# A change to a kernel

A Trainium2 kernel in raw Bass. Each change is traced through the code before it is run; then its result is given, and at the end why.

## The inputs

From the reference program:

~~~python
D_MODEL = 1024
BATCH = 1
SEQ = 128
DEPTH = 1
DEC_BATCH = 1
DEC_SEQ = 512
PAST_LEN = 128
GRID_W = 64
POOL_WIDTH = 512
POOL_GROUPS = 4
POOL_GROUP_DIM = POOL_WIDTH // POOL_GROUPS
POOL_WINDOWS = (2, 4, 8, 16)
N_RET_HEADS = 4
RET_DK = 128
RET_DV = 256
RET_QK_WIDTH = N_RET_HEADS * RET_DK
RET_V_WIDTH = N_RET_HEADS * RET_DV
IN_WIDTH = POOL_WIDTH + 2 * RET_QK_WIDTH + 2 * RET_V_WIDTH
RET_CHUNK = 128
N_BRANCHES = 2
N_EXPERTS = 16
EXPERT_FF = 2816
EC_CAPACITY_FACTOR = 2
ROPE_BASE = 10000.0
EPS = 1e-6
kernel_name = "hybrid_pool_retention_ec_moe_diffusion_step"
_drawn_inputs = setup_inputs
def setup_inputs(seed: int = 0) -> dict:
    key = jax.random.key(seed)
    ks = jax.random.split(key, 26)
    f32 = jnp.float32
    nrm = lambda k, shape, s: jax.random.normal(k, shape, f32) * s
    gamma0 = 1.0 - 2.0 ** (-5.0 - np.arange(N_RET_HEADS, dtype=np.float32))
    decay_init = jnp.asarray(np.log(-np.log(gamma0)).astype(np.float32))
    return {
        "x_prompt": nrm(ks[0], (BATCH, SEQ, D_MODEL), 1.0),
        "x_sample": nrm(ks[1], (DEC_BATCH, DEC_SEQ, D_MODEL), 1.0),
        "c": nrm(ks[2], (DEC_BATCH, D_MODEL), 1.0),
        "state_ret": nrm(ks[3], (DEC_BATCH, DEPTH, 2, N_RET_HEADS, RET_DK, RET_DV), 1.0),
        "c_ctx": nrm(ks[4], (D_MODEL,), 1.0),
        "w_ada": nrm(ks[5], (DEPTH, D_MODEL, 6 * D_MODEL), 0.5 * D_MODEL ** -0.5),
        "b_ada": nrm(ks[6], (DEPTH, 6 * D_MODEL), 0.02),
        "norm1_g": 1.0 + nrm(ks[7], (DEPTH, D_MODEL), 0.02),
        "w_in": nrm(ks[8], (DEPTH, D_MODEL, IN_WIDTH), D_MODEL ** -0.5),
        "w_pool": nrm(ks[9], (DEPTH, POOL_GROUPS, POOL_GROUP_DIM, POOL_GROUP_DIM), POOL_GROUP_DIM ** -0.5),
        "pool_scale": 1.0 + nrm(ks[10], (DEPTH, POOL_WIDTH), 0.02),
        "w_pool_out": nrm(ks[11], (DEPTH, POOL_WIDTH, D_MODEL), POOL_WIDTH ** -0.5),
        "ret_decay": decay_init[None, None, :] + nrm(ks[12], (DEPTH, 2, N_RET_HEADS), 0.05),
        "ret_gn_g": 1.0 + nrm(ks[13], (DEPTH, RET_V_WIDTH), 0.02),
        "w_ret_out": nrm(ks[14], (DEPTH, RET_V_WIDTH, D_MODEL), RET_V_WIDTH ** -0.5),
        "w_branch_gate": nrm(ks[15], (DEPTH, D_MODEL, N_BRANCHES * D_MODEL), D_MODEL ** -0.5),
        "b_branch_gate": nrm(ks[16], (DEPTH, N_BRANCHES * D_MODEL), 0.02),
        "w_out": nrm(ks[17], (DEPTH, D_MODEL, D_MODEL), D_MODEL ** -0.5),
        "norm2_g": 1.0 + nrm(ks[18], (DEPTH, D_MODEL), 0.02),
        "w_router": nrm(ks[19], (DEPTH, D_MODEL, N_EXPERTS), D_MODEL ** -0.5),
        "w_exp_gate": nrm(ks[20], (DEPTH, N_EXPERTS, D_MODEL, EXPERT_FF), D_MODEL ** -0.5),
        "w_exp_up": nrm(ks[21], (DEPTH, N_EXPERTS, D_MODEL, EXPERT_FF), D_MODEL ** -0.5),
        "w_exp_down": nrm(ks[22], (DEPTH, N_EXPERTS, EXPERT_FF, D_MODEL), EXPERT_FF ** -0.5),
        "final_norm_g": 1.0 + nrm(ks[23], (D_MODEL,), 0.02),
    }
def setup_inputs(seed=0):
    import zlib
    import numpy as np
    out = dict(_drawn_inputs(seed))
    spreads = {}
    factors = {'pool_scale': 8.0,
     'ret_gn_g': 8.0,
     'b_branch_gate': 8.0,
     'norm2_g': 8.0,
     'final_norm_g': 2.907}
    for name, (base, spread) in spreads.items():
        noise = np.random.default_rng([zlib.crc32(name.encode()), seed]).standard_normal(out[name].shape)
        drawn = base * np.exp(spread * noise) if base else spread * noise
        out[name] = __import__('jax').numpy.asarray(drawn.astype(out[name].dtype))
    for name, factor in factors.items():
        out[name] = (out[name] * factor).astype(out[name].dtype)
    return out
~~~

## The kernel

This version passes the check below. Parts that the changes do not touch are left out, as marked.

~~~python
import numpy as np
import concourse.bass as bass
from concourse import mybir
from contextlib import ExitStack
F32 = mybir.dt.float32
F32R = mybir.dt.float32r
I32 = mybir.dt.int32
U32 = mybir.dt.uint32
ALU = mybir.AluOpType
ACT = mybir.ActivationFunctionType
AX = mybir.AxisListType
P = 128
D = 1024
KT = D // P
L_S, L_P = 512, 128
NS = L_S // P
NT = NS + 1
T = L_S + L_P
# ... lines 19 to 23 left out
DV = 256
NE = 16
FF = 2816
C_S, C_P = 2 * L_S // NE, 2 * L_P // NE
CAP = C_S + C_P
GRID_W = 64
EPS = 1e-6
WB = 2048
# ... lines 32 to 50 stand in the diff
    i = np.arange(P, dtype=np.float32)
    t = np.zeros((P, C_END), np.float32)
    t[:, C_ID:C_ID + P] = np.eye(P, dtype=np.float32)
# ... lines 54 to 63 left out
    row, col = (tok // GRID_W).astype(np.float32), (tok % GRID_W).astype(np.float32)
# ... lines 65 to 93 left out
        for lt in range(NT + 1):
# ... lines 95 to 113 left out
        for lt in range(NT):
# ... lines 115 to 125 left out
    for lt in range(NT):
# ... lines 127 to 132 left out
        self.at = {u: i for i, (u, _) in enumerate(units)}
# ... lines 134 to 152 left out
def build(nc, x_prompt, x_sample, c, state_ret, c_ctx, w_ada, b_ada, norm1_g, w_in, w_pool, pool_scale,
# ... lines 154 to 156 left out
    with ctx:
        base = 16512
        def at(name, offset, shape, dt=F32):
            return nc.alloc_sbuf_tensor_at(name, shape, dt, offset=base + offset)
        A, X, CC, RT, HT, M0 = 0, 45056, 65536, 116736, 141312, 174080
# ... lines 162 to 203 left out
        kpow = misc("kpow", [P, 2])
        edge = misc("edge", [P, 4, 16])
        mv = misc("mv", [P, NT, 2])
        small = misc("small", [P, 64])
        wr_sb = misc("wr_sb", [P, KT, NE])
        wp_sb = misc("wp_sb", [P, 4, P])
        dead = place[0]
# ... lines 211 to 220 left out
        assert base + place[0] <= 229344, place[0]
        pool_a = at("pool_a", dead, [P, 2, 544])
        gtmp = at("gtmp", dead + 4352, [P, 2, HALF])
        rtmp = at("rtmp", dead + 6912, [P, 2, HALF])
        g1_b = at("g1_b", dead + 9472, [P, 2, D])
        gs2_b = at("gs2_b", dead + 17664, [P, 2, D])
# ... lines 227 to 256 stand in the diff
        y_sq = at("y_sq", CC + 20480, [P, D])
        bank = [ctx.enter_context(nc.psum_tensor(f"bank{i}", [P, 512], F32)) for i in range(8)]
        ada_ps = bank[7]
        h2_dram = nc.dram_tensor("h2_scratch", (T, D), F32, kind="Internal").ap()
        acc_dram = nc.dram_tensor("acc_scratch", (T, D), F32, kind="Internal").ap()
        ada_dram = nc.dram_tensor("ada_scratch", (96, P), F32, kind="Internal").ap()
        def sem(name):
            return ctx.enter_context(nc.semaphore(name))
        s_x = [sem(f"s_x{i}") for i in range(NT)]
        s_cond, s_const, s_decay, s_s0 = sem("s_cond"), sem("s_const"), sem("s_decay"), [sem("s_s0a"), sem("s_s0b")]
        s_pow = sem("s_pow")
# ... lines 268 to 280 left out
        s_kdec, s_qdec = sem("s_kdec"), sem("s_qdec")
        s_state, s_outst, s_stdma = sem("s_state"), sem("s_outst"), sem("s_stdma")
        s_mv, s_osq, s_on = sem("s_mv"), sem("s_osq"), sem("s_on")
        s_adar, s_adaw, s_bc = sem("s_adar"), sem("s_adaw"), sem("s_bc")
        s_gsil, s_gmul, s_ghi, s_glo = sem("s_gsil"), sem("s_gmul"), sem("s_ghi"), sem("s_glo")
        acc_read["state"], acc_read["product"] = s_state, s_gmul
        s_pool, s_pooled = sem("s_pool"), sem("s_pooled")
        s_x2in = [sem(f"s_x2in{i}") for i in range(NT)]
        s_mixfree = sem("s_mixfree")
        dve_step, act_step = sem("dve_step"), sem("act_step")
        s_sh2, s_lg, s_lgt, s_lg_rows = sem("s_sh2"), sem("s_lg"), sem("s_lgt"), sem("s_lg_rows")
# ... lines 292 to 302 stand in the diff
            return x_sample[0, lt * P:(lt + 1) * P, :] if lt < NS else x_prompt[0]
        def w_source(b):
            kind, i = b
            col = {"ada": 0, "u": 0, "q": 512, "k": 1024, "v": 1536, "g": 2560, "sr": D, "ro": 0, "sp": 0, "wo": 0}
            mat = {"ada": w_ada, "sr": w_branch_gate, "sp": w_branch_gate, "ro": w_ret_out, "wo": w_out}
# ... lines 308 to 310 left out
            o = col[kind] + 256 * i
            return m[0, :, o:o + 256].rearrange("(k p) f -> p k f", p=P), 256
        def wait_raw_free(eng, n):
            before = n - RAW_T
            if 0 <= before < WHOLE:
# ... lines 316 to 325 stand in the diff
                                   b_branch_gate[0], b_ada[0])):
                n = v.shape[0] // P
                if first <= i < last:
                    eng.dma_start(vec_rows[row:row + n, :], v.rearrange("(k p) -> k p", p=P)).then_inc(s_cond, 16)
                row += n
            assert row == N_VEC
        @block.sync
        def _(sp):
            sp.dma_start(ident[:], tables[:, C_ID:C_ID + P]).then_inc(s_cond, 16)
            load_vectors(sp, 0, 4)
            for n, b in enumerate(BLOCKS):
                wait_raw_free(sp, n)
                src, width = w_source(b)
                sp.dma_start(raw_t[:, n % RAW_T, :].rearrange("p (k f) -> p k f", f=width), src)\
# ... lines 340 to 359 stand in the diff
            for lt in range(NT):
                sp.wait_ge(s_y, lt + 1)
                dst = y_sample[0, lt * P:(lt + 1) * P, :] if lt < NS else y_prompt[0]
                sp.dma_start(dst, y_tile[:, lt, :]).then_inc(s_out, 16)
            sp.wait_ge(s_out, 16 * NT)
            sp.wait_ge(s_stdma, 16 * 2 * H)
        @block.gpsimd
        def _(pool):
# ... lines 368 to 476 left out
            for y in range(24, 40):
                ct, f = divmod(y - 24, 2)
                pool.wait_ge(s_ghi, y + 1)
                nc.gpsimd.tensor_tensor(act_lo[:, ct, f * HALF:(f + 1) * HALF], rtmp[:, y % 2, :],
                                        act_hi[:, ct, f * HALF:(f + 1) * HALF].bitcast(F32), ALU.subtract).then_inc(s_glo, 1)
# ... lines 482 to 484 left out
            for lt in range(NT):
                pool.wait_ge(s_h2, lt + 1)
                pool.dma_start(acc_dram[lt * P:(lt + 1) * P, :], x2[:, lt, :]).then_inc(s_acc, 16)
                pool.dma_start(h2_dram[lt * P:(lt + 1) * P, :], h2[:, lt % 3, :]).then_inc(s_h2w[lt], 16)
            pool.wait_ge(s_acc, 16 * NT)
# ... lines 490 to 496 stand in the diff
                               ada_row(5, cnd).to_broadcast([n, 8, P])).then_inc(s_g2, 16)
            def hold():
                nc.gpsimd.tensor_tensor(small[:, 62:64], kpow[:], kpow[:], ALU.add).then_inc(s_hold, 1)
            def gather():
                pool.indirect_dma_start(x_rows[:], None, h2_dram, bass.IndirectOffsetOnAxis(idx_gather[:, 0:1], 0))\
                    .then_inc(e_gath, 16)
            def scatter():
                pool.indirect_dma_start(acc_dram, bass.IndirectOffsetOnAxis(idx_scatter[:, 0:1], 0), out_rows[:], None,
                                        compute_op=ALU.add).then_inc(s_acc, 16)
            pool.wait_ge(e_idx, 1)
            hold()
            gather()
# ... lines 509 to 520 stand in the diff
            with pool.Fori(0, NE - 1) as e:
                expert(e, False)
            expert(NE - 1, True)
        def qk_t(s, tr):
# ... lines 525 to 527 left out
            dst = (q_t if kind == "q" else k_t)[:, 2 * i:2 * i + 2, lt * P:(lt + 1) * P]
            nc.scalar.activation(dst, src[:, 0:256].rearrange("p (a b) -> p a b", a=2), ACT.Copy)\
# ... lines 530 to 537 left out
        def _(act):
# ... lines 539 to 651 left out
            for m in range(32, 52):
# ... lines 653 to 667 left out
                for cc in range(4 if kind == "po" else 2):
                    for f in range(2):
# ... lines 670 to 683 left out
                        elif kind in ("sr", "sp"):
# ... lines 685 to 688 left out
                            dst, b0 = (mix, 8) if kind == "sr" else (sig_p, 0)
                            nc.scalar.activation(dst[:, ct, span], src, ACT.Sigmoid, bias=bbg[:, b0 + ct:b0 + ct + 1])\
                              .then_inc(acc_read["act"], 1)
                        elif kind == "po":
# ... lines 693 to 695 left out
                            nc.scalar.activation(act_hi[:, ct, span], rtmp[:, z % 2, :], ACT.Copy).then_inc(s_ghi, 1)
            for m in range(52, 56):
                split(m + 1)
            for lt in range(NT):
                act.wait_ge(s_x2, 3 * NT + lt + 1)
# ... lines 701 to 710 stand in the diff
                        act.wait_ge(s_lg, lt - 1)
# ... lines 712 to 750 stand in the diff
            for lt in range(NT):
                act.wait_ge(s_fin[lt], 16)
                tick(nc.scalar.activation(y_sq[:], y_tile[:, lt, :], ACT.Square, accum_out=small[:, lt:lt + 1]))
            act.wait_ge(s_rstd, 2 + NT + 1)
            nc.scalar.activation(small[:, 16:21], small[:, 8:13], ACT.Sqrt).then_inc(s_sqrt, 1)
        @block.vector
        def _(dve):
            steps = [0]
            def tick(ins):
# ... lines 760 to 916 left out
            for m in range(32, 52):
# ... lines 918 to 932 left out
                for cc in range(4 if kind == "po" else 2):
                    for f in range(2):
# ... lines 935 to 954 left out
                        elif kind == "po":
# ... lines 956 to 962 left out
                            nc.vector.tensor_tensor(rtmp[:, z % 2, :], src, sig_p[:, ct, span], ALU.mult)\
                              .then_inc(acc_read["dve"], 1)
                            dve.wait_ge(acc_read["dve"], DVE_READ[kind, i, cc, f])
                            nc.vector.tensor_tensor(rtmp[:, z % 2, :], rtmp[:, z % 2, :], mix[:, ct, span], ALU.add)\
                              .then_inc(s_gmul, 1)
# ... lines 968 to 974 stand in the diff
                cs = slice(i * 256, (i + 1) * 256)
                src = acc(("wo", i, lt))[:, 0:256]
# ... lines 977 to 981 left out
                nc.vector.tensor_tensor(tmp, src, g1_b[:, cnd, cs], ALU.mult).then_inc(acc_read["dve"], 1)
# ... lines 983 to 988 left out
            def second_norm(lt):
# ... lines 990 to 999 left out
                nc.vector.tensor_tensor(h2[:, lt % 3, :], h2[:, lt % 3, :], sh2_b[cnd][:], ALU.add).then_inc(s_h2, 1)
# ... lines 1001 to 1006 left out
                    if i == 3 and lt >= 1:
                        mean_square(lt - 1)
# ... lines 1009 to 1024 stand in the diff
            tick(nc.vector.reduce_max(small[:, 48:48 + NT], aff[:], AX.X))
            nc.vector.tensor_tensor(aff[:], aff[:], small[:, 48:48 + NT].unsqueeze(2).to_broadcast([P, NT, NE]),
                                    ALU.subtract).then_inc(s_rmax, 1)
            dve.wait_ge(s_rexp, 1)
            tick(nc.vector.reduce_sum(small[:, 48:48 + NT], aff[:], AX.X))
            tick(nc.vector.reciprocal(small[:, 40:40 + NT], small[:, 48:48 + NT]))
            nc.vector.tensor_tensor(aff[:], aff[:], small[:, 40:40 + NT].unsqueeze(2).to_broadcast([P, NT, NE]),
                                    ALU.mult).then_inc(s_aff, 1)
            dve.wait_ge(tr_read["act"], TR_READ_AF)
            for lo, n, cap, c0 in ((0, L_S, C_S, 0), (L_S, L_P, C_P, C_S)):
                src = 0
                for r in range(cap // 8):
# ... lines 1037 to 1040 left out
                    if r + 1 < cap // 8:
                        tick(nc.vector.match_replace(out=aff_t[:, 1 - src, lo:lo + n], in_to_replace=top_v[:, o],
                                                     in_values=cur, imm_value=-1.0))
                        src = 1 - src
            dve.wait_ge(s_top, CAP // 8)
            tick(nc.vector.tensor_copy(top_f[:], top_i[:]))
            nc.vector.tensor_scalar(top_f[:, C_S:CAP], top_f[:, C_S:CAP], float(L_S), None, ALU.add).then_inc(s_top, 1)
            src = tr(("ix", 0, 0))
            nc.vector.tensor_copy(idx_all[:], src[0:CAP, 0:NE]).then_inc(s_idx, 1)
            dve.wait_ge(s_idx, 1)
            nc.vector.tensor_copy(idx_gather[:], idx_all[:, 0:1]).then_inc(e_idx, 1)
# ... lines 1052 to 1104 stand in the diff
            dve.wait_ge(s_fg, 16)
            dve.wait_ge(act_step, 2 * NT)
            nc.vector.tensor_scalar(small[:, 8:13], small[:, 0:NT], 1.0 / D, EPS, ALU.mult, ALU.add).then_inc(s_rstd, 1)
            dve.wait_ge(s_sqrt, 1 + NT + 1)
            tick(nc.vector.reciprocal(small[:, 24:29], small[:, 16:21]))
            for lt in range(NT):
                nc.vector.scalar_tensor_tensor(out=y_tile[:, lt, :], in0=y_tile[:, lt, :], scalar=small[:, 24 + lt:25 + lt],
                                               in1=fg_b[:], op0=ALU.mult, op1=ALU.mult).then_inc(s_y, 1)
        @block.tensor
        def _(pe):
            mm = nc.tensor.matmul
# ... lines 1116 to 1125 left out
            def transpose(dst, src):
                n = src.shape[0]
                return nc.tensor.transpose(dst, src, ident[0:n, 0:n])
            def ada(b):
                n = INDEX["ada", b]
                pe.wait_ge(w_lo_done, n - WHOLE + 1)
                wh = wt_hi[:, n % SPLIT_T, :].rearrange("p (k f) -> p k f", k=KT)
                wl = wt_lo[:, n % SPLIT_T, :].rearrange("p (k f) -> p k f", k=KT)
                pairs = [pr for k in range(KT) for pr in ((sc_hi[:, :, k], wh[:, k, :]), (sc_lo[:, :, k], wh[:, k, :]),
# ... lines 1135 to 1138 left out
            def ada_channels(b):
                pe.wait_ge(acc_read["act"], ACT_READ["ada", b, 0])
                for j in range(2):
                    c0 = 2 * (2 * b + j)
                    ins = transpose(ada_ps[:, c0:c0 + 2], ada_row_sb[b >= 8][:, b % 2, j * P:(j + 1) * P])
                if b in (7, 23):
                    ins.then_inc(ada_done, 1)
            def three(out, pairs, count):
                i = 0
                for a, b in pairs:
                    ins = mm(out, a, b, start=i == 0, stop=i == count - 1)
                    i += 1
                return ins
            def by_tokens(b, hi, lo, after=None):
# ... lines 1153 to 1156 left out
                for lt in range(NT):
# ... lines 1158 to 1163 left out
                    pairs = [pr for k in range(KT) for pr in ((hi[:, k, sl], wh[:, k, :]), (lo[:, k, sl], wh[:, k, :]),
# ... lines 1165 to 1169 left out
            def by_channels(b, hi, lo, kts, width):
                m = INDEX[b]
                pe.wait_ge(w_lo_done, m - WHOLE + 1)
                wh = wt_hi[:, m % SPLIT_T, :].rearrange("p (k f) -> p k f", k=kts)
                wl = wt_lo[:, m % SPLIT_T, :].rearrange("p (k f) -> p k f", k=kts)
                for cc in range(width // P):
                    cs = slice(cc * P, (cc + 1) * P)
                    for f in range(2):
                        o = acc(b + (cc, f))[:, 0:HALF]
                        fs = slice(f * HALF, (f + 1) * HALF)
                        pairs = [pr for k in range(kts) for pr in (
# ... lines 1181 to 1185 left out
            for b in range(WHOLE):
# ... lines 1187 to 1189 left out
                for k in range(KT):
                    ins = mm(o, scond[:, :, k], w[:, k, :], start=k == 0, stop=k == KT - 1)
                ins.then_inc(acc_full, 1)
# ... lines 1193 to 1195 left out
            def h_transpose(lt):
                pe.wait_ge(s_xn, lt + 1)
                for i in range(2):
                    o = tr(("h", lt, i))
                    for a in range(4):
                        k = 4 * i + a
                        ins = transpose(o[:, a * P:(a + 1) * P], xn[:, lt % 2, k * P:(k + 1) * P])
                    ins.then_inc(tr_full, 1)
            h_transpose(0)
            def qk_transpose(s):
                kind, i = QKV[s // NT]
                lt = s % NT
                pe.wait_ge(s_rope, s + 1)
                o = tr(("t", kind, i, lt))
                for a in range(2):
                    src = q_rope[:, s % 2, a * P:(a + 1) * P] if kind == "q" else k_n[:, lt, i * 256 + a * P:i * 256 + (a + 1) * P]
                    ins = transpose(o[:, a * P:(a + 1) * P], src)
                ins.then_inc(tr_full, 1)
# ... lines 1214 to 1222 left out
            def on_transpose(h):
                for lt in range(NT):
                    pe.wait_ge(s_on, NT * h + lt + 1)
                    o = tr(("on", h, lt))
                    for a in range(2):
                        ins = transpose(o[:, a * P:(a + 1) * P], o_raw[:, lt, a * P:(a + 1) * P])
# ... lines 1229 to 1233 left out
            for h in range(H):
# ... lines 1235 to 1242 left out
                for lt in range(NT + 1):
# ... lines 1244 to 1246 left out
                    if lt:
# ... lines 1248 to 1251 left out
                        if t < NS:
                            mm(o, qf[:, t, :], s0[:, h % 2, 0, :] if t == 0 else states[:, t - 1, :], start=False, stop=False)
                            ins = mm(o, qb[:, t, :], s0[:, h % 2, 1, :] if t == 3 else states[:, 3 + 2 - t, :],
# ... lines 1255 to 1262 left out
            for m in range(32, 52):
# ... lines 1264 to 1276 left out
                hi, lo = {"ro": (ret_hi, ret_lo), "po": (py_hi, py_lo)}.get(kind, (act_hi, act_lo))
# ... lines 1278 to 1285 left out
            def h2_transpose(lt):
                pe.wait_ge(s_h2, lt + 1)
                for i in range(2):
                    o = tr(("h2", lt, i))
                    for a in range(4):
# ... lines 1291 to 1297 stand in the diff
            pe.wait_ge(s_const, 16 * N_CONST)
            for lt in range(NT):
                if lt + 1 < NT:
                    h2_transpose(lt + 1)
                pe.wait_ge(tr_read["act"], TR_READ_H2[lt])
                for k in range(KT):
                    ins = mm(bank[lt][0:NE, 0:P], wr_sb[:, k, :], h2_t[:, lt % 2, k * P:(k + 1) * P],
                             start=k == 0, stop=k == KT - 1)
                ins.then_inc(s_lg, 1)
            pe.wait_ge(s_lgt, NT)
            for lt in range(NT):
                ins = transpose(bank[7][:, lt * NE:(lt + 1) * NE], lg_t[:, lt * P:(lt + 1) * P])
            ins.then_inc(s_lg, 1)
            pe.wait_ge(s_aff, 1)
            for i, tiles in ((0, range(NS)), (1, (NS,))):
                o = tr(("af", i, 0))
                for lt in tiles:
                    ins = transpose(o[0:NE, (lt % NS) * P:(lt % NS + 1) * P], aff[:, lt, :])
                ins.then_inc(tr_full, 1)
# ... lines 1317 to 1377 stand in the diff
    out, n = {}, 0
    for u, e in units:
# ... lines 1380 to 1416 left out
~~~

## The check

Each version is built for the chip and then run in the instruction-level simulator with its race detector on. The run must end, and the outputs must be finite and agree with the reference within bounds. A version can fail by a data race, a semaphore race, a deadlock, NaN or inf, wrong values, a read of memory that it has not written, or a refusal by the build. The simulator fills memory that was never written with NaN and refuses most reads of bytes that still belong to an earlier tile.

## Change 1, to the kernel above

~~~diff
--- before.py
+++ after.py
@@ -32,19 +32,12 @@
 RAW_T = 3
 SPLIT_T = 2
 WHOLE = 8
-FB = 352
-NJ = FF // FB
-DQ = 256
-NQ = D // DQ
 FT = FF // P
-FTH = FT // 2
-EB = KT * FB
-assert EB == FTH * DQ
-NB = 2 * NJ + 2 * NQ
-RAW_E = 6
-SPLIT_E = 3
-TILE_EDGE = (0, 2, 5, 8, 11)
-NG = NJ + 2
+GROUP = (0, 6, 12, 18, 22)
+NG = 4
+NB = 24
+SLOTS = 12
+DOWN_AT, DOWN_N = (0, 3, 6, 9), (3, 3, 3, 2)
 C_ID, C_DPL, C_DMI, C_QF, C_QB, C_KP, C_COS, C_SIN, C_EDGE, C_END = (
     0, 128, 256, 384, 512, 640, 642, 642 + 512, 642 + 1024, 642 + 1024 + 64)
 def shape_tables():
@@ -227,30 +220,31 @@
         adar = at("adar", dead + 25856, [96, P])
         assert dead + 25856 + 512 <= 229344 - base
         h2 = at("h2", RT, [P, 3, D])
-        h2_t = at("h2_t", RT + 16384, [P, 2, D])
         x2_sq = at("x2_sq", HT, [P, D])
-        sh2_b = [at("sh2_sample", A + 40960, [P, D]), at("sh2_prompt", dead, [P, D])]
-        lg_t = at("lg_t", HT + 29056, [NE, T])
-        aff = at("aff", HT + 28672, [P, NT, NE])
-        aff_t = at("aff_t", HT, [NE, 2, T])
-        top_v = at("top_v", HT + 5120, [NE, CAP])
-        top_i = at("top_i", HT + 5504, [NE, CAP], U32)
-        top_f = at("top_f", HT + 5888, [NE, CAP])
-        idx_all = at("idx_all", HT + 6272, [CAP, NE], I32)
-        gate_all = at("gate_all", HT + 6336, [CAP, NE])
-        raw_e = at("raw_e", CC, [P, RAW_E, EB])
-        we_hi = [at(f"we_hi{i}", o, [P, EB], F32R) for i, o in enumerate((A, A + 11264, HT + 12288))]
-        we_lo = [at(f"we_lo{i}", o, [P, EB], F32R) for i, o in enumerate((A + 22528, A + 33792, dead + 9472))]
-        xs_hi, xs_lo = at("xs_hi", X, [P, KT, CAP], F32R), at("xs_lo", X + 2560, [P, KT, CAP], F32R)
-        x_rows = at("x_rows", X + 5120, [CAP, D])
-        out_rows = at("out_rows", X + 9216, [CAP, D])
-        g2_rows = at("g2_rows", X + 13312, [CAP, D])
-        silu_g = at("silu_g", X + 17408, [CAP, 2, FB])
-        hid = at("hid", HT + 6400, [CAP, 4 * FB])
-        hd_hi, hd_lo = at("hd_hi", HT + 23552, [P, FT, CAP], F32R), at("hd_lo", dead, [P, FT, CAP], F32R)
-        gate_cur = at("gate_cur", HT + 12160, [CAP, 1])
-        idx_gather = at("idx_gather", HT + 12192, [CAP, 1], I32)
-        idx_scatter = at("idx_scatter", HT + 12224, [CAP, 1], I32)
+        sh2_b = [at("sh2_sample", dead + 26400, [P, D]), at("sh2_prompt", dead, [P, D])]
+        tail = HT + 14336
+        h2_t = at("h2_t", tail, [P, 2, D])
+        hid_t = at("hid_t", tail, [P, FT, CAP])
+        aff_t = at("aff_t", tail + 8192, [NE, 2, T])
+        top_v = at("top_v", tail + 13312, [NE, CAP])
+        top_i = at("top_i", tail + 13696, [NE, CAP], U32)
+        top_f = at("top_f", tail + 14080, [NE, CAP])
+        idx_all = at("idx_all", tail + 14464, [CAP, NE], I32)
+        gate_all = at("gate_all", tail + 14528, [CAP, NE])
+        gate_cur = at("gate_cur", tail + 14592, [CAP, 1])
+        idx_gather = at("idx_gather", tail + 14624, [CAP, 1], I32)
+        idx_scatter = at("idx_scatter", tail + 14656, [CAP, 1], I32)
+        lg_t = at("lg_t", tail + 14720, [NE, T])
+        aff = at("aff", tail + 17280, [P, NT, NE])
+        assert 17280 + NT * NE * 4 <= HT + 32768 - tail
+        ring = [at("ring0", CC, [P, 4 * FF]), at("ring1", A, [P, 4 * FF]), at("ring2", CC + 45056, [P, 4 * FF])]
+        assert CC + 45056 + 16 * FF == tail
+        x_rows = at("x_rows", X, [CAP, D])
+        out_rows = at("out_rows", X + 4096, [CAP, D])
+        g2_rows = at("g2_rows", X + 8192, [CAP, D])
+        silu_g = at("silu_g", X + 12288, [P, FT, CAP])
+        x_t = at("x_t", dead, [P, KT, CAP])
+        out_t = at("out_t", dead + 4352, [P, KT, CAP])
         fg_b = at("fg_b", dead + 26400, [P, D])
         assert dead + 26400 + 4096 <= 229344 - base, dead
         y_tile = at("y_tile", CC, [P, NT, D])
@@ -292,11 +286,12 @@
         s_h2, s_h2w, s_acc = sem("s_h2"), [sem(f"s_h2w{i}") for i in range(NT)], sem("s_acc")
         s_rmax, s_rexp, s_aff = sem("s_rmax"), sem("s_rexp"), sem("s_aff")
         s_top, s_idx = sem("s_top"), sem("s_idx")
-        e_landed = [sem(f"e_landed{i}") for i in range(RAW_E)]
-        e_hi, e_lo, e_used = sem("e_hi"), sem("e_lo"), sem("e_used")
-        e_silu, e_hid, e_tr, e_tr_hi, e_tr_split = (sem(n) for n in ("e_silu", "e_hid", "e_tr", "e_tr_hi", "e_tr_split"))
-        s_hold, s_h2_gone = sem("s_hold"), sem("s_h2_gone")
-        e_out, e_idx, e_gath, s_g2 = sem("e_out"), sem("e_idx"), sem("e_gath"), sem("s_g2")
+        e_landed = [sem(f"e_landed{i}") for i in range(SLOTS)]
+        e_used, e_gfull, e_ufull, e_dfull = sem("e_used"), sem("e_gfull"), sem("e_ufull"), sem("e_dfull")
+        e_silu, e_hid, e_xt, e_x = sem("e_silu"), sem("e_hid"), sem("e_xt"), sem("e_x")
+        e_osb = {"act": sem("e_osb_act"), "dve": sem("e_osb_dve")}
+        e_outt, e_out = sem("e_outt"), sem("e_out")
+        s_hold, e_idx, e_gath, s_g2 = sem("s_hold"), sem("e_idx"), sem("e_gath"), sem("s_g2")
         s_fin, s_y, s_out = [sem(f"s_fin{i}") for i in range(NT)], sem("s_y"), sem("s_out")
         block = ctx.enter_context(nc.Block())
         def x_dram(lt):
@@ -316,10 +311,12 @@
                 eng.wait_ge(acc_full, ACC.full(("ada", before, 0)))
             elif before >= WHOLE:
                 eng.wait_ge(w_lo_done, before - WHOLE + 1)
-        def e_block(n):
-            if n < 2 * NJ:
-                return (w_exp_gate, w_exp_up)[n % 2], n // 2
-            return w_exp_down, n - 2 * NJ
+        def slot(n):
+            z = n % SLOTS
+            return ring[z // 4][:, z % 4 * FF:(z % 4 + 1) * FF]
+        def down_slot(n):
+            i = n % 4
+            return ring[n % SLOTS // 4][:, DOWN_AT[i] * D:(DOWN_AT[i] + DOWN_N[i]) * D]
         def load_vectors(eng, first, last):
             row = 0
             for i, v in enumerate((c[0], c_ctx, norm1_g[0], norm2_g[0], ret_gn_g[0], pool_scale[0],
@@ -340,20 +337,17 @@
                   .then_inc(w_landed[n % RAW_T], 16)
             with sp.Fori(0, NE) as e:
                 for n in range(NB):
-                    sp.wait_ge(e_lo, e * NB + n + 1)
-                    if n == 4:
-                        sp.wait_ge(s_h2_gone, 1)
-                    m, j = e_block(n)
-                    slot = raw_e[:, n % RAW_E, :]
-                    if n < 2 * NJ:
-                        src = m[0, bass.ds(e, 1), :, j * FB:(j + 1) * FB].rearrange("a (k p) f -> p (a k) f", p=P)
-                        dst = slot.rearrange("p (k f) -> p k f", f=FB)
+                    sp.wait_ge(e_used, e * NB + n + 1 + (1 if n >= 16 and n % 4 < 3 else 0))
+                    if n < 16:
+                        m, k = (w_exp_gate, w_exp_up)[n // KT], n % KT
+                        src = m[0, bass.ds(e, 1), k * P:(k + 1) * P, :].rearrange("a p f -> p (a f)")
+                        dst = slot(n)
                     else:
-                        q, part = j // 2, j % 2
-                        src = m[0, bass.ds(e, 1), part * FTH * P:(part + 1) * FTH * P, q * DQ:(q + 1) * DQ]\
+                        t = FT // 2 * ((n - 16) // 4) + DOWN_AT[n % 4]
+                        src = w_exp_down[0, bass.ds(e, 1), t * P:(t + DOWN_N[n % 4]) * P, :]\
                             .rearrange("a (k p) f -> p (a k) f", p=P)
-                        dst = slot.rearrange("p (k f) -> p k f", f=DQ)
-                    sp.dma_start(dst, src).then_inc(e_landed[n % RAW_E], 16)
+                        dst = down_slot(n).rearrange("p (k f) -> p k f", f=D)
+                    sp.dma_start(dst, src).then_inc(e_landed[n % SLOTS], 16)
             sp.wait_ge(s_acc, 16 * NT + 16 * NE)
             for lt in range(NT):
                 sp.dma_start(y_tile[:, lt, :], acc_dram[lt * P:(lt + 1) * P, :]).then_inc(s_fin[lt], 16)
@@ -490,7 +484,7 @@
             for lt in range(NT):
                 pool.wait_ge(s_h2w[lt], 16)
             pool.wait_ge(tr_full, TR.full(("h2", NT - 1, 1)))
-            nc.gpsimd.tensor_copy(small[:, 56:57], kpow[:, 0:1]).then_inc(s_h2_gone, 1)
+            nc.gpsimd.tensor_copy(small[:, 56:57], kpow[:, 0:1]).then_inc(e_used, 4)
             pool.dma_start(fg_b[:], final_norm_g.rearrange("(a n) -> a n", a=1).to_broadcast([P, D])).then_inc(s_fg, 16)
             for cnd, lo, n in ((0, 0, C_S), (1, C_S, C_P)):
                 pool.dma_start(g2_rows[lo:lo + n, :].rearrange("p (j q) -> p j q", j=8),
@@ -509,12 +503,12 @@
             def expert(e, last):
                 if not last:
                     pool.wait_ge(e_idx, 2 * e + 2)
-                    pool.wait_ge(e_tr, NG * e + NG)
+                    pool.wait_ge(e_xt, 2 * e + 2)
                     pool.wait_ge(s_hold, 2 * e + 1)
                     hold()
                     gather()
                 pool.wait_ge(e_idx, 2 * e + 3 if not last else 2 * e + 2)
-                pool.wait_ge(e_out, NQ * e + 2 * NQ)
+                pool.wait_ge(e_out, 2 * e + 2)
                 pool.wait_ge(s_hold, 2 * e + 2 if not last else 2 * e + 1)
                 hold()
                 scatter()
@@ -701,10 +695,6 @@
                 tick(nc.scalar.activation(x2_sq[:], x2[:, lt, :], ACT.Square, accum_out=small[:, lt:lt + 1]))
                 act.wait_ge(s_rstd, 3 + lt)
                 nc.scalar.activation(small[:, 16 + lt:17 + lt], small[:, 8 + lt:9 + lt], ACT.Sqrt).then_inc(s_sqrt, 1)
-            def e_split(e, n):
-                act.wait_ge(e_landed[n % RAW_E], (e * (NB // RAW_E) + n // RAW_E + 1) * 16)
-                act.wait_ge(e_used, e * NB + n + 1)
-                nc.scalar.activation(we_hi[n % SPLIT_E][:], raw_e[:, n % RAW_E, :], ACT.Copy).then_inc(e_hi, 1)
             for lt in range(NT):
                 for i in range(2):
                     if lt >= 2 and i == 0:
@@ -712,39 +702,31 @@
                     src = tr(("h2", lt, i))
                     nc.scalar.activation(h2_t[:, lt % 2, i * 512:(i + 1) * 512], src[:, :], ACT.Copy)\
                       .then_inc(tr_read["act"], 1)
-                if lt == 1 or lt == 2:
-                    e_split(0, lt - 1)
             act.wait_ge(s_rmax, 1)
             nc.scalar.activation(aff[:], aff[:], ACT.Exp).then_inc(s_rexp, 1)
             for i, n in ((0, L_S), (1, L_P)):
                 src = tr(("af", i, 0))
                 nc.scalar.activation(aff_t[:, 0, i * L_S:i * L_S + n], src[0:NE, 0:n], ACT.Copy).then_inc(tr_read["act"], 1)
-            def tr_hi(e, g):
-                act.wait_ge(e_tr, NG * (e + 1) + g + 1)
-                dst, n = (xs_hi, 4) if g >= NJ else (hd_hi, TILE_EDGE[g % 4 + 1] - TILE_EDGE[g % 4])
-                t0 = 4 * (g - NJ) if g >= NJ else FTH * (g // 4) + TILE_EDGE[g % 4]
-                nc.scalar.activation(dst[:, t0:t0 + n, :], bank[5 + g % 2][:, 0:n * CAP].rearrange("p (a b) -> p a b", a=n),
-                                     ACT.Copy).then_inc(e_tr_hi, 1 if not (isinstance(e, int) and e < 0 and g == NJ) else NJ + 1)
-            e_split(0, 2)
-            tr_hi(-1, NJ)
-            tr_hi(-1, NJ + 1)
-            act.wait_ge(s_idx, 2)
-            nc.scalar.activation(small[:, 61:62], small[:, 24:25], ACT.Copy).then_inc(e_silu, NJ)
+            def x_to_t(e):
+                for i in range(2):
+                    act.wait_ge(e_xt, 2 * e + i + 1)
+                    nc.scalar.activation(x_t[:, 4 * i:4 * i + 4, :],
+                                         bank[i][:, 0:4 * CAP].rearrange("p (a b) -> p a b", a=4), ACT.Copy).then_inc(e_x, 1)
+            x_to_t(0)
             def expert(e, last):
-                for n in range(NB):
-                    j = n // 2
-                    if n < 2 * NJ and n % 2 == 0:
-                        act.wait_ge(e_used, e * NB + n + 1 + SPLIT_E)
-                        act.wait_ge(e_hid, NJ * e + NJ + j - 1)
-                        nc.scalar.activation(silu_g[:, j % 2, :], bank[j % 2][0:CAP, 0:FB], ACT.Silu).then_inc(e_silu, 1)
-                    if n in TR_AFTER:
-                        g = TR_AFTER[n]
-                        if g < NJ or not last:
-                            tr_hi(e, g)
-                    if n + SPLIT_E < NB:
-                        e_split(e, n + SPLIT_E)
-                    elif not last:
-                        e_split(e + 1, n + SPLIT_E - NB)
+                for g in range(NG):
+                    n = GROUP[g + 1] - GROUP[g]
+                    if g < NG - 1:
+                        act.wait_ge(e_gfull, 3 * e + g + 1)
+                    else:
+                        act.wait_ge(e_used, SLOTS + NB * e + 8)
+                    nc.scalar.activation(silu_g[:, GROUP[g]:GROUP[g + 1], :],
+                                         bank[g][:, 0:n * CAP].rearrange("p (a b) -> p a b", a=n), ACT.Silu).then_inc(e_silu, 1)
+                if not last:
+                    x_to_t(e + 1)
+                act.wait_ge(e_used, SLOTS + NB * e + NB)
+                nc.scalar.activation(out_t[:, 4:8, :], bank[3][:, 0:4 * CAP].rearrange("p (a b) -> p a b", a=4), ACT.Copy)\
+                  .then_inc(e_osb["act"], 1)
             with act.Fori(0, NE - 1) as e:
                 expert(e, False)
             expert(NE - 1, True)
@@ -968,7 +950,7 @@
                             z += 1
             dve.wait_ge(s_glo, z)
             nc.vector.tensor_copy(small[:, 61:62], kpow[:, 0:1]).then_inc(s_mixfree, 1)
-            nc.vector.tensor_copy(small[:, 59:60], kpow[:, 0:1]).then_inc(e_lo, RAW_E)
+            nc.vector.tensor_copy(small[:, 59:60], kpow[:, 0:1]).then_inc(e_used, 4)
             dve.wait_ge(s_bc, 64)
             def residual(i, lt):
                 cnd = int(lt == NS)
@@ -1009,16 +991,10 @@
             mean_square(NT - 1)
             second_norm(NT - 2)
             second_norm(NT - 1)
-            def e_split(e, n):
-                dve.wait_ge(e_hi, e * NB + n + 1)
-                nc.vector.tensor_tensor(we_lo[n % SPLIT_E][:], raw_e[:, n % RAW_E, :],
-                                        we_hi[n % SPLIT_E][:].bitcast(F32), ALU.subtract).then_inc(e_lo, 1)
             dve.wait_ge(s_h2, NT)
             for lt in range(NT):
                 dve.wait_ge(s_lg, lt + 1)
                 nc.vector.tensor_copy(lg_t[:, lt * P:(lt + 1) * P], bank[lt][0:NE, 0:P]).then_inc(s_lgt, 1)
-                if lt == 1 or lt == 3:
-                    e_split(0, lt // 2)
             dve.wait_ge(s_lg, NT + 1)
             nc.vector.tensor_copy(aff[:], bank[7][:, 0:NT * NE].rearrange("p (a b) -> p a b", a=NT)).then_inc(s_lg_rows, 1)
             dve.wait_ge(s_lg_rows, 1)
@@ -1052,53 +1028,34 @@
             src = tr(("ga", 0, 0))
             nc.vector.tensor_copy(gate_all[:], src[0:CAP, 0:NE]).then_inc(s_idx, 1)
             dve.wait_ge(s_idx, 2)
-            def tr_lo(e, g, inc=1):
-                dve.wait_ge(e_tr_hi, NG * (e + 1) + g + 1)
-                hi, lo, n = (xs_hi, xs_lo, 4) if g >= NJ else (hd_hi, hd_lo, TILE_EDGE[g % 4 + 1] - TILE_EDGE[g % 4])
-                t0 = 4 * (g - NJ) if g >= NJ else FTH * (g // 4) + TILE_EDGE[g % 4]
-                nc.vector.tensor_tensor(lo[:, t0:t0 + n, :], bank[5 + g % 2][:, 0:n * CAP].rearrange("p (a b) -> p a b", a=n),
-                                        hi[:, t0:t0 + n, :].bitcast(F32), ALU.subtract).then_inc(e_tr_split, inc)
-            e_split(0, 2)
-            tr_lo(-1, NJ, NJ + 1)
-            tr_lo(-1, NJ + 1)
-            nc.vector.tensor_copy(small[:, 58:59], kpow[:, 0:1]).then_inc(e_hid, NJ)
-            nc.vector.tensor_copy(small[:, 57:58], kpow[:, 0:1]).then_inc(e_out, NQ)
             dve.wait_ge(s_g2, 32)
             def expert(e, last):
                 if not last:
                     dve.wait_ge(e_gath, 16 * e + 16)
                     nc.vector.tensor_copy(idx_gather[:], idx_all[:, bass.ds(e + 1, 1)]).then_inc(e_idx, 1)
-                for n in range(NB):
-                    j = n // 2
-                    if n < 2 * NJ and n % 2:
-                        dve.wait_ge(e_used, e * NB + n + 1 + SPLIT_E)
-                        dve.wait_ge(e_silu, NJ * e + NJ + j + 1)
-                        g = j - 3 - (j % 4 == 3)
-                        dve.wait_ge(e_tr, NG * e + (NG + g + 1 if g >= 0 else NJ + g + 1))
-                        nc.vector.tensor_tensor(hid[:, (j % 4) * FB:(j % 4 + 1) * FB], silu_g[:, j % 2, :],
-                                                bank[2 + j % 2][0:CAP, 0:FB], ALU.mult).then_inc(e_hid, 1)
-                    if n == 11:
-                        dve.wait_ge(s_acc, 16 * NT + 16 * e)
-                        col = slice(e, e + 1) if isinstance(e, int) else bass.ds(e, 1)
-                        nc.vector.tensor_copy(idx_scatter[:], idx_all[:, col]).then_inc(e_idx, 1)
-                        nc.vector.tensor_copy(gate_cur[:], gate_all[:, col]).then_inc(s_idx, 1)
-                    if n in TR_AFTER:
-                        g = TR_AFTER[n]
-                        if g < NJ or not last:
-                            tr_lo(e, g)
-                    if n >= 2 * NJ and n % 2:
-                        q = (n - 2 * NJ) // 2
-                        dve.wait_ge(e_used, e * NB + n + 1 + SPLIT_E)
-                        if q == 0:
-                            dve.wait_ge(s_idx, e + 3)
-                        nc.vector.scalar_tensor_tensor(
-                            out=out_rows[:, q * DQ:(q + 1) * DQ], in0=bank[DOWN_BANK[q % 2]][0:CAP, 0:DQ],
-                            scalar=gate_cur[:, 0:1], in1=g2_rows[:, q * DQ:(q + 1) * DQ],
-                            op0=ALU.mult, op1=ALU.mult).then_inc(e_out, 1)
-                    if n + SPLIT_E < NB:
-                        e_split(e, n + SPLIT_E)
-                    elif not last:
-                        e_split(e + 1, n + SPLIT_E - NB)
+                for g in range(NG):
+                    n = GROUP[g + 1] - GROUP[g]
+                    if g < NG - 1:
+                        dve.wait_ge(e_ufull, 3 * e + g + 1)
+                    else:
+                        dve.wait_ge(e_used, SLOTS + NB * e + 16)
+                    dve.wait_ge(e_silu, NG * e + g + 1)
+                    nc.vector.tensor_tensor(hid_t[:, GROUP[g]:GROUP[g + 1], :], silu_g[:, GROUP[g]:GROUP[g + 1], :],
+                                            bank[4 + g][:, 0:n * CAP].rearrange("p (a b) -> p a b", a=n), ALU.mult)\
+                      .then_inc(e_hid, 1)
+                dve.wait_ge(s_acc, 16 * NT + 16 * e)
+                col = slice(e, e + 1) if isinstance(e, int) else bass.ds(e, 1)
+                nc.vector.tensor_copy(idx_scatter[:], idx_all[:, col]).then_inc(e_idx, 1)
+                nc.vector.tensor_copy(gate_cur[:], gate_all[:, col]).then_inc(s_idx, 1)
+                dve.wait_ge(e_dfull, e + 1)
+                nc.vector.tensor_copy(out_t[:, 0:4, :], bank[2][:, 0:4 * CAP].rearrange("p (a b) -> p a b", a=4))\
+                  .then_inc(e_osb["dve"], 1)
+                dve.wait_ge(s_idx, e + 3)
+                for i in range(2):
+                    dve.wait_ge(e_outt, 2 * e + i + 1)
+                    nc.vector.scalar_tensor_tensor(
+                        out=out_rows[:, i * 512:(i + 1) * 512], in0=bank[6 + i][0:CAP, :], scalar=gate_cur[:, 0:1],
+                        in1=g2_rows[:, i * 512:(i + 1) * 512], op0=ALU.mult, op1=ALU.mult).then_inc(e_out, 1)
             with dve.Fori(0, NE - 1) as e:
                 expert(e, False)
             expert(NE - 1, True)
@@ -1291,7 +1248,7 @@
                         k = 4 * i + a
                         ins = transpose(o[:, a * P:(a + 1) * P], h2[:, lt % 3, k * P:(k + 1) * P])
                         if k == 0 and lt == 0:
-                            ins.then_inc(e_used, SPLIT_E)
+                            ins.then_inc(e_used, 4)
                     ins.then_inc(tr_full, 1)
             h2_transpose(0)
             pe.wait_ge(acc_read["dve"], DVE_READ["wo", 3, NT - 1])
@@ -1317,61 +1274,72 @@
             pe.wait_ge(s_top, CAP // 8 + 1)
             transpose(tr(("ix", 0, 0))[0:CAP, 0:NE], top_f[:]).then_inc(tr_full, 1)
             transpose(tr(("ga", 0, 0))[0:CAP, 0:NE], top_v[:]).then_inc(tr_full, 1)
-            def group(e, g):
-                if g >= NJ:
-                    pe.wait_ge(e_gath, 16 * e + 32)
-                else:
-                    pe.wait_ge(e_hid, NJ * e + NJ + g + 1)
-                if not (isinstance(e, int) and e < 0):
-                    pe.wait_ge(e_tr_split, NG * e + NG + g - 1)
-                n = 4 if g >= NJ else TILE_EDGE[g % 4 + 1] - TILE_EDGE[g % 4]
-                for i in range(n):
-                    t = 4 * (g - NJ) + i if g >= NJ else TILE_EDGE[g % 4] + i
-                    src = (x_rows if g >= NJ else hid)[:, t * P:(t + 1) * P]
-                    ins = transpose(bank[5 + g % 2][:, i * CAP:(i + 1) * CAP], src)
-                ins.then_inc(e_tr, NJ + 1 if isinstance(e, int) and e < 0 and g == NJ else 1)
+            def x_transpose(e):
+                pe.wait_ge(e_gath, 16 * e + 16)
+                for i in range(2):
+                    for a in range(4):
+                        k = 4 * i + a
+                        ins = transpose(bank[i][:, a * CAP:(a + 1) * CAP], x_rows[:, k * P:(k + 1) * P])
+                    ins.then_inc(e_xt, 1)
+            def out_transpose():
+                for i in range(2):
+                    for a in range(4):
+                        ins = transpose(bank[6 + i][0:CAP, a * P:(a + 1) * P], out_t[:, 4 * i + a, :])
+                    ins.then_inc(e_outt, 1)
+            def landed(e, n):
+                pe.wait_ge(e_landed[n % SLOTS], 32 * e + 16 * (n // SLOTS) + 16)
+            def hidden(e, n, first):
+                k, up = n % KT, n // KT
+                landed(e, n)
+                w = slot(n)
+                for t in range(FT):
+                    g = t // 6
+                    if k == 0 and t == 12 and not first:
+                        if not up:
+                            pe.wait_ge(e_osb["act"], e)
+                            pe.wait_ge(e_osb["dve"], e)
+                        else:
+                            pe.wait_ge(e_out, 2 * e)
+                    o = bank[4 * up + g][:, (t - GROUP[g]) * CAP:(t - GROUP[g] + 1) * CAP]
+                    ins = mm(o, w[:, t * P:(t + 1) * P], x_t[:, k, :], start=k == 0 and t == GROUP[g], stop=k == KT - 1,
+                             skip_group_check=True)
+                    if k == KT - 1 and t + 1 == GROUP[g + 1] and g < NG - 1:
+                        ins.then_inc(e_ufull if up else e_gfull, 1)
+                ins.then_inc(e_used, 1)
+            def down(e, n):
+                landed(e, n)
+                w = down_slot(n).rearrange("p (k f) -> p k f", f=D)
+                for i in range(DOWN_N[n % 4]):
+                    t = FT // 2 * ((n - 16) // 4) + DOWN_AT[n % 4] + i
+                    if t in GROUP:
+                        pe.wait_ge(e_hid, NG * e + GROUP.index(t) + 1)
+                    for j in range(KT):
+                        o = bank[2 + j // 4][:, j % 4 * CAP:(j % 4 + 1) * CAP]
+                        ins = mm(o, w[:, i, j * P:(j + 1) * P], hid_t[:, t, :], start=t == 0 and j % 4 == 0, stop=t == FT - 1,
+                                 skip_group_check=True)
+                        if t == FT - 1 and j == 3:
+                            ins.then_inc(e_dfull, 1)
+                ins.then_inc(e_used, 1)
+            def expert(e, first, last):
+                pe.wait_ge(e_x, 2 * e + 2)
+                for n in range(2 * KT):
+                    hidden(e, n, first)
+                    if n == 1 and not first:
+                        out_transpose()
+                pe.wait_ge(e_silu, NG * e + NG)
+                for n in range(2 * KT, NB):
+                    down(e, n)
+                    if n == 18 and not last:
+                        x_transpose(e + 1)
             pe.wait_ge(s_idx, 2)
-            group(-1, NJ)
-            group(-1, NJ + 1)
-            def expert(e, last):
-                for n in range(NB):
-                    j = n // 2
-                    pe.wait_ge(e_lo, e * NB + n + 1 + RAW_E)
-                    wh, wl = we_hi[n % SPLIT_E][:], we_lo[n % SPLIT_E][:]
-                    if n < 2 * NJ:
-                        if n == 0:
-                            pe.wait_ge(e_tr_split, NG * e + NG)
-                        if n % 2 == 0:
-                            pe.wait_ge(e_silu, NJ * e + NJ + j - 1)
-                        else:
-                            pe.wait_ge(e_hid, NJ * e + NJ + j - 1)
-                        o = bank[2 * (n % 2) + j % 2][0:CAP, 0:FB]
-                        wh, wl = (w.rearrange("p (k f) -> p k f", k=KT) for w in (wh, wl))
-                        pairs = [pr for k in range(KT) for pr in (
-                            (xs_hi[:, k, :], wh[:, k, :]), (xs_lo[:, k, :], wh[:, k, :]), (xs_hi[:, k, :], wl[:, k, :]))]
-                        three(o, pairs, 3 * KT).then_inc(e_used, 1)
-                    else:
-                        q, part = (n - 2 * NJ) // 2, n % 2
-                        if part == 0:
-                            pe.wait_ge(e_out, NQ * e + NQ + q - 1)
-                        if q == 0:
-                            pe.wait_ge(e_tr_split, NG * e + NG + 4 + 4 * part)
-                        o = bank[DOWN_BANK[q % 2]][0:CAP, 0:DQ]
-                        wh, wl = (w.rearrange("p (k f) -> p k f", k=FTH) for w in (wh, wl))
-                        for i in range(FTH):
-                            t = part * FTH + i
-                            for z, (a, b) in enumerate(((hd_hi, wh), (hd_lo, wh), (hd_hi, wl))):
-                                ins = mm(o, a[:, t, :], b[:, i, :], start=t == 0 and z == 0, stop=t == FT - 1 and z == 2)
-                        ins.then_inc(e_used, 1)
-                    if n in TR_AFTER:
-                        g = TR_AFTER[n]
-                        if g < NJ or not last:
-                            group(e, g)
-            with pe.Fori(0, NE - 1) as e:
-                expert(e, False)
-            expert(NE - 1, True)
-DOWN_BANK = (4, 7)
-TR_AFTER = {**{2 * g + 2: g for g in range(NJ)}, 2 * NJ + 3: NJ, 2 * NJ + 4: NJ + 1}
+            x_transpose(0)
+            expert(0, True, False)
+            with pe.Fori(1, NE - 1) as e:
+                expert(e, False, False)
+            expert(NE - 1, False, True)
+            pe.wait_ge(e_osb["act"], NE)
+            pe.wait_ge(e_osb["dve"], NE)
+            out_transpose()
 N_CONST = 6
 N_VEC = 108
 def _counts(units, engine):
~~~

### Trace

1. Hunks in order.
   - Constants: GROUP, NB=24, SLOTS=12 and DOWN tables replace the split tables.
   - SBUF map: `ring` at CC, A and CC+45056; `h2_t`, `hid_t`, `aff_t`, `lg_t` and index buffers at `tail`; sample `sh2_b` at dead+26400; `x_t`, `out_t` at dead; `silu_g` at X+12288.
   - Semaphores: one `e_used` takes over `e_lo` and `s_h2_gone`; `e_gfull`, `e_ufull`, `e_dfull`, `e_xt`, `e_x`, `e_osb`, `e_outt` are new.
   - `slot`/`down_slot` helpers and the SP load loop; Pool `e_used`+4, with `expert` on `e_xt`/`e_out`.
   - ACT: splits removed; `x_to_t`, silu and half of `out_t` added.
   - DVE: `e_used`+4; splits removed; multiply, other half of `out_t` and scaling added.
   - PE: `e_used`+4; transposed fp32 expert matmuls in banks 0-7.

2. Space. CAP=64+16=80. A ring part is 4*2816*4=45056 B: ring0 65536..110592, ring1 0..45056, ring2 110592..155648. HT+14336=155648, so the assert holds. In `tail`, `hid_t` is 22*80*4=7040, below `aff_t` at 8192; `aff_t` ends at 13312; `lg_t` runs 14720..17280; `aff` ends at 17600 of 18432. `silu_g` ends at X+19328 of 20480. `x_t` is dead..2560 and `out_t` dead+4352..6912. Nothing live together overlaps here.

3. Who frees the rings first? `e_used` gets 4 from DVE, 4 from PE, 4 from Pool: 12 = SLOTS.
   - Slots 0-3 (waits 1..4) are ring0, exactly the bytes of the old `raw_e` slots 0-3, freed by the same DVE copy.
   - Slots 4-7 (waits 5..8) are A. PE's first h2 transpose comes after every "wo" matmul, and matmuls complete in program order. `sh2_sample` has left A+40960.
   - Slots 8-11 (waits 9..12) cover `h2` and `x2_sq`. Pool's copy follows `s_h2w` and `tr_full` of the last h2 transpose. `x2_sq` is finished before the last `s_h2`.

4. Can the wrong increment meet an SP wait, now that three engines share `e_used`? DVE's +4 precedes its `s_h2` increments in the DVE FIFO, and PE's +4 waits for `s_h2` >= 1. Pool's +4 waits for the last `tr_full`, after PE's. PE's block increments need `e_x`, hence `e_xt`, hence `e_gath`, hence a gather that Pool issues after its copy and `hold()`. The last link rests on Pool queue order; the Trainium skill calls that queue FIFO but says Q7 cores do not synchronise between instructions. No direct wait closes it. Yet after the copy there come several DMAs, `pool.wait_ge(e_idx, 1)` for the whole routing chain, and a `hold()` that each core runs after its share of the copy. This stays the residual risk.

5. Steady ring reuse. Global block G is loaded at `e_used` >= G+1, meaning 12 initial plus block G-12 used. Down block i=0 covers floats 0..3072 of a part and so crosses slot 1 (2816); i=1 reaches 6144 in slot 2; i=2 reaches 9216 in slot 3; i=3 is 9216..11264. The extra 1 for `n % 4 < 3` covers the second slot: n=16 waits 18, so block 5 is used. Next expert n=5 (2816..5632) overlaps down 16 and 17; its wait 24+6=30 means 18 blocks used, through 17. n=7 waits 32, through 19. No slot is overwritten early.

6. Landing counts: two loads per slot per expert, `32 * e + 16 * (n // SLOTS) + 16`. For e=0 they are 16 and 32; for e=15 they are 496 and 512. A slot's next load follows its use, so one DMA per semaphore is in flight.

7. Down tiles: 11*((n-16)//4)+{0,3,6,9} with counts 3,3,3,2 gives 0..10 and 11..21. GROUP starts 0, 6, 12, 18 each occur, waiting for `e_hid` 4e+1..4e+4.

8. Accumulation. Six tiles of 80 are 480 columns, inside a bank. `start=k == 0 and t == GROUP[g]` clears the bank's bits once over all four quadrants, the other tiles of k=0 find clear bits and overwrite, and k>=1 adds. Down uses 320 columns in banks 2 and 3, started at t=0, j=0 and 4. Does x_transpose between n=18 and 19 disturb them? It touches banks 0 and 1 only. This is the idiom the Trainium skill's PSUM page allows for several groups in one bank.

9. Bank ownership.
   - Banks 0, 1: rewritten by x_transpose after `e_silu` 4e+4; by the next gate after `e_x` 2e+2.
   - Banks 2, 3: next gate waits `e_osb` for both engines at t=12.
   - Banks 4, 5: `e_hid` is waited in down.
   - Banks 6, 7: out_transpose at n=1 follows that `e_hid`; up waits `e_out` 2e at its k=0, t=12.
   - `e_gfull`, `e_ufull` and `e_dfull` fire as PE moves to another bank; group 3 uses `e_used` 12+24e+8 and +16.
   - For e=0, `s_idx` >= 2 puts the routing readers behind.

10. SBUF hazards. `x_t` is rewritten after `e_xt`, itself after all hidden blocks. `out_t` is rewritten by ACT after `e_used` 12+24e+24 and by DVE after `e_dfull`, both behind the earlier out_transpose. `silu_g` and `hid_t` follow PE's next-expert matmuls, which follow `e_hid` and down. `x_rows` waits `e_xt` 2e+2. `out_rows`, `idx_scatter` and `gate_cur` are behind `s_acc` 16*NT+16e, and `gate_cur` is read after `s_idx` e+3.

11. Deadlock? For e=0, PE at n=18 needs `e_gath` 32; Pool issues that on `e_idx` 2, from DVE after `e_gath` 16. Pool then waits `e_out` 2, which needs out_transpose in PE expert 1 at n=1. That needs `e_x` 4 (gather 1 done, ACT `x_to_t(1)` before its last wait) and `e_osb` 1. All arrive. `e_out` 2 then frees expert 1's n=8. At e=15 no gather is issued, and PE's tail waits `e_osb` 16 before out_transpose. The waits on `s_hold` run 1, 2, 3 and on to 31 in step. No cycle.

12. Shapes and operands. The stationary is 128x128 fp32, the moving 128x80; x transpose takes [80,128] to [128,80], out takes [128,80] to [80,128], and `ident[0:n, 0:n]` fits. The up product and the scaling each read one PSUM tensor. The view `a p f -> p (a f)` merges a unit dimension of foreign stride; the old down view merged one too, with 11 of 22 tiles. Full fp32 replaces a three-term split, so accuracy does not fall.

13. Moved buffers with hidden neighbours. `sh2_sample` now shares dead+26400 with `fg_b`, whose DMA follows the last `tr_full`, thus every DVE read. Its own load, and what held those bytes earlier, are in left-out lines. `h2_t` now lies in HT behind PE's transposes, after all "wo" reads. `y_tile` and `y_sq` wait on every scatter.

14. Weighing: ring reuse, banks, counts and index hand-offs all close. The riskiest new access is the down load that straddles two slots, closed by `sp.wait_ge(e_used, e * NB + n + 1 + (1 if n >= 16 and n % 4 < 3 else 0))`. What remains is the shared `e_used` at Pool's increment and the unseen `sh2_sample` load. The forecast is a pass.

Verdict before the run: it passes the check (chance of passing: 72 in 100).

### Result

The version failed with a semaphore race.

~~~text
SemaphoreRace: PE (I-7560) increments semaphore 194:e_used from 12 to 13 and is not ordered after SP (I-333)'s wait for it >= 9, which can be met by Pool (I-739) (incremented it to 12) and also by this update: on hardware the wait may pass after either.
~~~

## Trying a fix

Step 4's residual risk is the fault: Pool (I-739) lifts `e_used` to 12 with its copy, nothing waits for that completion, and PE (I-7560) adds the 13th unordered against SP's (I-333) wait for 9. PE must wait for 12 before its first block.

~~~diff
--- before.py
+++ after.py
@@ -1333,4 +1333,5 @@
                         x_transpose(e + 1)
             pe.wait_ge(s_idx, 2)
+            pe.wait_ge(e_used, SLOTS)
             x_transpose(0)
             expert(0, True, False)
~~~

The count reaches 12 only with all three increments of 4, and PE's block increments now follow that wait, so they are ordered after everything that SP's waits for 1 to 12 count. Pool's copy needs only earlier h2 writes and transposes, so no cycle arises. Later increments of `e_used` come from PE alone. The remaining risk is a later fault that the early stop hid, such as a left-out line touching a moved buffer. Chance of passing: 84 in 100.

The patched version passed the check.

The run confirms that one PE wait closes the race; the patched version was not run on a chip. It is a cure: real order, no check loosened. It also orders `x_transpose(0)` after the completion of Pool's copy, which no wait did before. Two claims are false: "nothing waits for that completion" (SP's waits for 9 to 12 do; PE had none), and that the copy "needs only" h2 writes and transposes, since `pool.wait_ge(s_acc, 16 * NT)` also precedes it.

## Why change 1 failed

An increment that a wait did not count, but that could meet it in place of one that it counted, must be ordered after that wait, or after the increments that it counted. The message reports that PE's increment is not ordered after the wait, and nothing ordered it after Pool's increment either. Before the change, DVE alone raised `e_lo`, Pool alone `s_h2_gone` and PE alone `e_used`.

The wait can be met by either increment, as the message says, but by the printed code this would harm no data. Pool waits for `s_h2w` and the last `tr_full` before both the copy and the gather, and PE's block needs that gather. So if PE's increment met the wait, `h2` would already be read and `x2_sq` finished; a missing grant only makes later counts stricter. That `x2_sq` is finished rests partly on left-out lines of `second_norm`, and any other earlier use of the bytes of slots 8 to 11 may stand in left-out lines too.

The trace in hindsight. Step 4 went wrong. It asked the right question, named the right pair and even wrote "No direct wait closes it." It then set that aside with "Yet after the copy there come several DMAs", which treats elapsed work as order. Step 14 kept it as a leftover risk and still forecast a pass.

The arithmetic was not done: without Pool's grant, 4 + 4 + 1 = 9, exactly SP's wait for block 8. Nor did any step check whether PE's increment follows SP's wait: SP sends blocks 0 to 7 before that wait, and PE's first block needs block 0 but none of blocks 8 to 11. The printed code shows both, and `hold()` followed at once by `gather()` has no `s_hold` wait between them. Step 5's reuse counts (18 and 20 blocks used for waits 30 and 32) hold.

To carry over. When a change merges separate grants into one counting semaphore raised by several engines, check for each wait whether an increment that it is not meant to count could reach its threshold without the intended grant. Such an increment must be ordered after the wait or after the increments that the wait counted; work that merely stands in between is not an order.
